# A change to a kernel

A Trainium2 kernel in Tile. Each change is traced through the code before it is run; then its result is given, and at the end why.

## The inputs

From the reference program:

~~~python
D_MODEL = 1024
BATCH = 1
SEQ = 128
DEPTH = 1
DEC_BATCH = 1
DEC_SEQ = 512
PAST_LEN = 256
GRID_W = 64
HEAD_DIM = 64
MIX_A = D_MODEL // 2
MIX_B = D_MODEL // 4
MIX_C = D_MODEL - MIX_A - MIX_B
N_HEADS_A = MIX_A // (2 * HEAD_DIM)
KEY_DIM_B = HEAD_DIM
VAL_DIM_B = HEAD_DIM
N_HEADS_B = MIX_B // VAL_DIM_B
N_HEADS_C = MIX_C // HEAD_DIM
N_KV_C = N_HEADS_C // 2
GQA_GROUP = N_HEADS_C // N_KV_C
D_FF = 4 * D_MODEL
Q_BLOCK = 128
CHUNK = 64
ROPE_THETA = 10000.0
ROPE_AXIS_PAIRS = HEAD_DIM // 4
ALPHA = (2 * DEPTH) ** 0.25
BETA = (8 * DEPTH) ** -0.25
LN_EPS = 1e-6
RMS_EPS = 1e-6
F_MIN = 1e-6
PROJ_SIZES = (MIX_A, MIX_A, MIX_A,
              N_HEADS_B * KEY_DIM_B, N_HEADS_B * KEY_DIM_B,
              N_HEADS_B * KEY_DIM_B,
              N_HEADS_B * VAL_DIM_B, N_HEADS_B * VAL_DIM_B,
              MIX_C, N_KV_C * HEAD_DIM, N_KV_C * HEAD_DIM)
N_IN = sum(PROJ_SIZES)
kernel_name = 'hybrid_diffusion_diffattn_hgrn2_gqa_step'
~~~

The reference program's inputs, by name, type and shape:

~~~text
x_prompt: float32 [1, 128, 1024]
x_sample: float32 [1, 512, 1024]
cache_a_k: float32 [1, 1, 256, 4, 2, 64]
cache_a_v: float32 [1, 1, 256, 4, 128]
cache_c_k: float32 [1, 1, 256, 2, 64]
cache_c_v: float32 [1, 1, 256, 2, 64]
state_b_fwd: float32 [1, 1, 4, 64, 64]
state_b_bwd: float32 [1, 1, 4, 64, 64]
c: float32 [1, 1024]
c_ctx: float32 [1024]
w_ada: float32 [1, 1024, 6144]
b_ada: float32 [1, 6144]
w_in: float32 [1, 1024, 3328]
w_out: float32 [1, 1024, 1024]
lam_q1: float32 [1, 64]
lam_k1: float32 [1, 64]
lam_q2: float32 [1, 64]
lam_k2: float32 [1, 64]
subln_g: float32 [1, 128]
lb_logits_fwd: float32 [1, 256]
lb_logits_bwd: float32 [1, 256]
gnorm_g: float32 [1, 64]
qnorm_g: float32 [1, 64]
knorm_g: float32 [1, 64]
ln1_g: float32 [1, 1024]
ln1_b: float32 [1, 1024]
ln2_g: float32 [1, 1024]
ln2_b: float32 [1, 1024]
w_ff1: float32 [1, 1024, 4096]
w_ff2: float32 [1, 4096, 1024]
~~~

## The kernel

This version passes the check below. Parts that the changes do not touch are left out, as marked.

~~~python
import itertools
import math
from contextlib import ExitStack
import numpy as np
import concourse.bass as bass
import concourse.tile as tile
from concourse import mybir
from concourse._compat import with_exitstack
F32 = mybir.dt.float32
F32R = mybir.dt.float32r
U8 = mybir.dt.uint8
AF = mybir.ActivationFunctionType
# ... lines 13 to 15 left out
P = 128
D = 1024
NK = D // P
NTOK = 640
NT = NTOK // P
NLAT = 512
NPAST = 256
NKEY = NLAT + NPAST
NKC = NKEY // P
HD = 64
# ... lines 26 to 29 left out
HALF = NTOK // 2
ALPHA = 2.0 ** 0.25
LAM_INIT = 0.8 - 0.6 * math.exp(0.0)
# ... lines 33 to 39 left out
GMAX = 3 * P
NWS = 5
NWR = 2
COL_QA, COL_KA, COL_VA = 0, 512, 1024
COL_QB, COL_FF, COL_FB, COL_IB = 1536, 1792, 2048, 2304
COL_C = 2816
def f32(ap):
    return ap.bitcast(F32)
@with_exitstack
# ... lines 49 to 72 stand in the diff
    G.memset(one, 1.0)
    xh = ctile("xh", [P, NK, NTOK], F32R)
    xl = ctile("xl", [P, NK, NTOK], F32R)
    def split(hi, lo, src):
        A.copy(hi, src)
        V.tensor_tensor(lo, src, f32(hi), op=ALU.subtract)
    def wslots(name, src, cols, kper, row0=0, nslot=None, queue=None):
        n = sum(w for _, w in cols)
        nslot = nslot or NK // kper
        out = []
        for s in range(nslot):
            raw = wp.tile([P, kper * n], F32, tag="wr", name=f"{name}_r{s}", bufs=NWR)
            lo = wp.tile([P, kper * n], F32R, tag="wl", name=f"{name}_l{s}", bufs=NWS)
            hi = wp.tile([P, kper * n], F32R, tag="wh", name=f"{name}_h{s}", bufs=NWS)
            lv = lo.rearrange("p (k n) -> p k n", n=n)
            rv = raw.rearrange("p (k n) -> p k n", n=n)
            off = 0
            r0 = row0 + s * kper * P
            for c0, w in cols:
                (queue or nc.sync).dma_start(
                    rv[:, :, off : off + w],
                    src[r0 : r0 + kper * P, c0 : c0 + w].rearrange("(k p) n -> p k n", p=P),
                )
                off += w
            split(hi, lo, raw)
            hv = hi.rearrange("p (k n) -> p k n", n=n)
            for k in range(kper):
                out.append((hv[:, k, :], lv[:, k, :]))
        return out
    def mm3(ps, s, m, start, stop):
        PE.matmul(ps, s[0], m[0], start=start, stop=False)
        PE.matmul(ps, s[0], m[1], start=False, stop=False)
        PE.matmul(ps, s[1], m[0], start=False, stop=stop)
    def xcols(k, c0, n):
        return (xh[:, k, c0 : c0 + n], xl[:, k, c0 : c0 + n])
    cs = ctile("cs", [P, NK, P], F32R)
    def ada_rows(pool_ps, r, name, parts, c0s):
        n = 2 * P
        off = 0
        for c0, w in c0s:
            nc.gpsimd.dma_start(r[4:5, off : off + w], T["b_ada"][:, c0 : c0 + w])
            off += w
        ps = pool_ps(name)
        for k in range(NK):
            PE.matmul(ps[:, :n], cs[:, k, :], parts[k][0], start=(k == 0), stop=False)
            PE.matmul(ps[:, :n], cs[:, k, :], parts[k][1], start=False, stop=(k == NK - 1))
        A.copy(r[0:4, :], ps[0:4, :n])
        return r
    masks = ctile("masks", [P, 6, P], U8)
    sc1 = ctile("sc1", [P, NK, 2])
# ... lines 123 to 129 stand in the diff
    mixed = mixed_pool.tile([P, NK, NTOK], F32, tag="mixed", name="mixed")
    ib = mixed[:, 0:2, :].rearrange("p a (b c) -> p (a b c)", c=P).rearrange("p (t v) -> p t v", v=256)
    gb = mixed[:, 2:4, :].rearrange("p a (b c) -> p (a b c)", c=P).rearrange("p (t v) -> p t v", v=256)
    ob = mixed[:, 6:8, :].rearrange("p a (b c) -> p (a b c)", c=P).rearrange("p (t v) -> p t v", v=256)
# ... lines 134 to 161 stand in the diff
                    nc.sync.dma_start(
                        raw[:, :, i, :],
                        T["w_ada"][s * 512 : (s + 1) * 512, c0 : c0 + P].rearrange("(k p) n -> p k n", p=P),
# ... lines 165 to 184 stand in the diff
                for k in range(4):
                    parts.append((hi[:, k].rearrange("p a b -> p (a b)"), lo[:, k].rearrange("p a b -> p (a b)")))
            r = ada_rows(lambda nm: pp.tile([P, 512], F32, tag="ada", name=f"psada_{nm}"),
                         sp.tile([5, 2 * P], F32, tag="adar", name=f"adar{j}", bufs=2),
# ... lines 189 to 204 stand in the diff
        for t in range(NT):
            A.copy(ib[:, t, :], acc[t][:, 0:256])
            V.tensor_copy(gb[:, t, :], acc[t][:, 256:512])
    p1 = big.enter_context(tc.tile_pool(name="p1", bufs=1, reuse_waits="tile"))
    pps = big.enter_context(tc.tile_pool(name="p1ps", bufs=2, space=PSUM, reuse_waits="tile"))
    def ps_mm(name):
        return pps.tile([P, 512], F32, tag="mm", name=name, bufs=2)
    def ps_o(name):
        return pps.tile([P, 512], F32, tag="o", name=name, bufs=2)
    def ps_s(name):
        return pps.tile([P, 1024], F32, tag="s", name=name, bufs=2)
    def p1t(tag, shape, dtype=F32, bufs=1, name=None):
        return p1.tile(shape, dtype, tag=tag, name=name or tag, bufs=bufs)
# ... lines 218 to 230 left out
    for i, nm in enumerate(("lam_q1", "lam_k1", "lam_q2", "lam_k2")):
# ... lines 232 to 236 left out
    A.activation(lam[:, 0:2], lam[:, 0:2], AF.Exp)
    V.tensor_tensor(lam[:, 2:3], lam[:, 0:1], lam[:, 1:2], op=ALU.subtract)
    V.tensor_scalar_add(lam[:, 2:3], lam[:, 2:3], LAM_INIT)
    A.activation(lam[:, 3:4], lam[:, 2:3], AF.Abs)
    V.tensor_scalar_max(lam[:, 3:4], lam[:, 3:4], 1.0)
    V.reciprocal(lam[:, 4:5], lam[:, 3:4])
    V.tensor_tensor(lam[:, 5:6], lam[:, 2:3], lam[:, 4:5], op=ALU.mult)
    V.tensor_scalar(lam[:, 5:6], lam[:, 5:6], -1.0, None, op0=ALU.mult)
    V.tensor_tensor(lam[:, 6:7], lam[:, 4:5], lam[:, 4:5], op=ALU.mult)
    V.tensor_scalar(lam[:, 6:7], lam[:, 6:7], EPS, LN_FLOOR, op0=ALU.mult, op1=ALU.max)
# ... lines 247 to 257 stand in the diff
    V.tensor_tensor(lbt[:, 3, :], lbt[:, 2, :], lbt[:, 2, :], op=ALU.subtract)
    V.tensor_scalar(lbt[:, 4, :], lbt[:, 3, :], -1.0, 1.0, op0=ALU.mult, op1=ALU.add)
    def halves(ps):
        return ps.rearrange("p (a b) -> p a b", a=2)[:, :, 0:HALF]
    def hv(t):
        return t.rearrange("p (a b) -> p a b", a=2)
    def fm_gemm(ps, wk, c0):
        for k in range(NK):
            h, l = wk[k][0][:, c0 : c0 + P], wk[k][1][:, c0 : c0 + P]
            for st, mv, first, last in ((h, xh, True, False), (h, xl, False, False), (l, xh, False, True)):
                for a in range(2):
                    PE.matmul(ps[:, a * 512 : a * 512 + HALF], st, mv[:, k, a * HALF : (a + 1) * HALF],
                              start=first and k == 0, stop=last and k == NK - 1)
    def sigmoid_(t):
        A.activation(t, t, AF.Exp, scale=-1.0)
        A.activation(t, t, AF.Ln, bias=one)
# ... lines 274 to 280 stand in the diff
        sigmoid_(x)
        V.tensor_scalar(x, x, lbt[:, 4, h : h + 1], lbt[:, 3, h : h + 1], op0=ALU.mult, op1=ALU.add)
        V.tensor_scalar_max(x, x, F_MIN)
        V.tensor_scalar(k, x, -1.0, 1.0, op0=ALU.mult, op1=ALU.add)
        A.activation(x, x, AF.Ln)
        V.tensor_tensor_scan(b[0:HD], scanm[0:HD], x[0:HD], 0.0, op0=ALU.mult, op1=ALU.add)
        V.tensor_tensor_scan(b[HD:P, ::-1], scanm[HD:P], x[HD:P, ::-1], 0.0, op0=ALU.mult, op1=ALU.add)
        bk[h], bb[h] = k, b
    def fb_chunk(i):
# ... lines 290 to 292 left out
        wk = wslots(f"wfb{i}", T["w_in"], cols, 4)
# ... lines 294 to 298 left out
    def qb_chunk():
        wk = wslots("wqb", T["w_in"], ((COL_QB, 256),), 4)
        for j in range(2):
# ... lines 302 to 307 left out
            bq.append(q)
    lq, lk = {}, {}
    for i, L in enumerate(LEVELS):
        lqk = p1t(("u0", "u1", "u2", "u10")[i], [P, 2, GMAX], name=f"b_lqk{L}")
        G.memset(lqk, 0.0)
        lq[L], lk[L] = lqk[:, 0, :], lqk[:, 1, :]
    def mrep(i, n):
# ... lines 315 to 326 stand in the diff
        nc.gpsimd.dma_start(st[0:HD, 1, :], T["state_b_fwd"][h])
        nc.gpsimd.dma_start(st[HD:P, NT - 1, :], T["state_b_bwd"][h])
        bc = b.rearrange("p (c t) -> p c t", t=P)
        A.activation(dec[0:HD], bc[0:HD, :, P - 1], AF.Exp)
        A.activation(dec[HD:P], bc[HD:P, :, 0], AF.Exp)
        A.activation(qhat, b, AF.Exp)
        V.tensor_tensor(qhat, qhat, q, op=ALU.mult)
        khts = []
        for c0, ncg in GROUPS:
            n = ncg * P
            t0 = c0 * P
# ... lines 338 to 344 stand in the diff
                                bc[r, c0 : c0 + ncg, e : e + 1].to_broadcast([HD, ncg, P]), op=ALU.subtract)
            A.activation(kh[:, 0:n], kh[:, 0:n], AF.Exp, scale=-1.0)
            V.tensor_tensor(kh[:, 0:n], kh[:, 0:n], kv, op=ALU.mult)
            pt = ps_o(f"pskht{h}{c0}")
            for c in range(ncg):
                PE.transpose(pt[:, c * P : (c + 1) * P], kh[:, c * P : (c + 1) * P], ident)
            kht = p1t("b_kht", [P, GMAX], bufs=2, name=f"b_kht{h}{c0}")
            A.copy(kht[:, 0:n], pt[:, 0:n])
            khts.append(kht)
            def level_mm(dst, kt, qt, rows_=slice(0, P)):
# ... lines 355 to 401 left out
        for (c0, ncg), kht in zip(GROUPS, khts):
# ... lines 403 to 414 left out
        po = ps_o(f"psob{h}")
# ... lines 416 to 421 left out
    def b_final():
# ... lines 423 to 430 left out
        A.activation(ss, ss, AF.Ln, scale=1.0 / HD, bias=eps)
        A.activation(ss, ss, AF.Exp, scale=-0.5)
        V.tensor_tensor(o4, o4, ss.rearrange("p (g o) -> p g o", o=1).to_broadcast([P, NT * NHB, HD]), op=ALU.mult)
        V.tensor_tensor(o4, o4, gng.rearrange("p (o v) -> p o v", o=1).to_broadcast([P, NT * NHB, HD]), op=ALU.mult)
        V.tensor_scalar_max(sq, g1, X_FLOOR)
        sigmoid_(sq)
        V.tensor_tensor(sq, sq, g1, op=ALU.mult)
        V.tensor_tensor(o1, o1, sq, op=ALU.mult)
        for i in range(2):
            pt = ps_s(f"psbt{i}")
# ... lines 441 to 458 stand in the diff
        g = Grp()
        g.name = name
        g.ck = p1t("b_kht", [P, 2, P], bufs=2, name=f"ck{name}")
# ... lines 462 to 472 stand in the diff
        g.kl = p1t("a_kl", [P, NKEY], F32R, name=f"kl{g.name}")
        for lo, n, srcs in ((0, NLAT, [z[:, g.kcol : g.kcol + P] for z in g.z[1:]]),
                            (NLAT, NPAST, [g.ck[:, 0, :], g.ck[:, 1, :]])):
            pk = ps_o(f"psk{g.name}{lo}")
            for i, s in enumerate(srcs):
                PE.transpose(pk[:, i * P : (i + 1) * P], s, ident)
            for m in range(2):
                r = slice(m * HD, (m + 1) * HD)
                for r2 in (slice(0, HD), slice(HD, P)):
                    A.copy(g.kd[m][r2, lo : lo + n], pk[r, 0:n])
                V.tensor_tensor(g.kl[r, lo : lo + n], pk[r, 0:n], f32(g.kd[m][r, lo : lo + n]), op=ALU.subtract)
    def queries(g, pairs):
        g.q = {}
        for j, (col, ms) in enumerate(pairs):
# ... lines 487 to 489 left out
            for hf, (tag, m) in enumerate(ms):
                qt = p1t(("a_q0", "a_q1", "b_k0", "b_k1")[tag], [P, NLAT], F32R, name=f"q{g.name}{tag}")
                src = pq[hf * HD : (hf + 1) * HD, :]
# ... lines 493 to 505 left out
    def softmax_map(g, tag, t, sm, col, name):
        qt, m = g.q[tag]
        ps = ps_s(f"pss{name}")
        qs = slice((t - 1) * P, t * P)
        r = slice(m * HD, (m + 1) * HD)
        for lo, n in ((0, 512), (512, 256)):
            PE.matmul(ps[:, lo : lo + n], qt[:, qs], g.kd[m][:, lo : lo + n], start=True, stop=False)
            PE.matmul(ps[:, lo : lo + n], qt[r, qs], g.kl[r, lo : lo + n], start=False, stop=True)
        nm = p1t("a_nm", [P, 1], bufs=4, name=f"nm{name}")
        V.tensor_reduce(nm, ps[:, 0:NKEY], axis=AX.X, op=ALU.max, negate=True)
        pr = p1t(f"u{next(p_count) % 3}", [P, NKEY], name=f"p{name}")
# ... lines 517 to 528 stand in the diff
            mm3(po, (g.vh[:, c, :], g.vl[:, c, :]), (h, l), c == 0, c == NKC - 1)
    pt_count = itertools.count()
    p_count = itertools.count()
    def pt_tiles(name):
        i = next(pt_count) % 2
        return [[p1t(f"u{4 + 4 * i + 2 * j + s}", [P, 3, 256], F32R, name=f"t{j}{s}{name}") for s in range(2)]
                for j in range(2)]
    def a_gemm(h):
        g = new_grp(f"A{h}", T["cache_a_k"][:, h * P : (h + 1) * P], T["cache_a_v"][:, h * P : (h + 1) * P])
        g.kcol = P
        wk = wslots(f"wa{h}", T["w_in"], [(c + h * P, P) for c in (COL_QA, COL_KA, COL_VA)], 2)
        for t in range(NT):
            ps = ps_mm(f"psA{h}{t}")
# ... lines 542 to 557 stand in the diff
        A.activation(sq[:, 0:n], po, AF.Square)
        pm = ps_o(f"psms{h}{c0}")
        PE.matmul(pm[:, 0:n], onesn, sq[:, 0:n], start=True, stop=True)
        A.activation(sq[:, 0:n], pm[:, 0:n], AF.Ln, bias=epsA)
        A.activation(sq[:, 0:n], sq[:, 0:n], AF.Exp, scale=-0.5)
        V.scalar_tensor_tensor(mixed[:, h, c0 : c0 + n], po, subc, sq[:, 0:n], op0=ALU.mult, op1=ALU.mult)
    def a_ctx(g, h):
        ps = ps_s(f"pscs{h}").rearrange("p (m k) -> p m k", m=2)
        for m in range(2):
            r = slice(m * HD, (m + 1) * HD)
            PE.matmul(ps[:, m, 0:P], g.cqk[r, 0, :], g.cqk[r, 2, :], start=True, stop=True)
        nm = p1t("a_cnm", [P, 2], bufs=2, name=f"cnm{h}")
        sm = p1t("a_csm", [P, 2], bufs=2, name=f"csm{h}")
        V.tensor_reduce(nm, ps[:, :, 0:P], axis=AX.X, op=ALU.max, negate=True)
        pr = p1t("b_b0", [P, 512], name=f"cp{h}")
# ... lines 573 to 575 left out
        V.reciprocal(sm, sm)
        V.tensor_tensor(sm, sm, cvec, op=ALU.mult)
        V.tensor_scalar(pr[:, P : 2 * P], pr[:, P : 2 * P], sm[:, 1:2], None, op0=ALU.mult)
        V.scalar_tensor_tensor(pr[:, 0:P], pr[:, 0:P], sm[:, 0:1], pr[:, P : 2 * P], op0=ALU.mult, op1=ALU.add)
        pt = ps_o(f"psct{h}")
        PE.transpose(pt[:, 0:P], pr[:, 0:P], ident)
        A.copy(pr[:, 2 * P : 3 * P], pt[:, 0:P])
        po = ps_o(f"psco{h}")
        PE.matmul(po[:, 0:P], g.z[0][:, 2 * P : 3 * P], pr[:, 2 * P : 3 * P], start=True, stop=True)
        a_norm(po[:, 0:P], P, h, 0)
# ... lines 586 to 608 stand in the diff
        wk = wslots("wc", T["w_in"], ((COL_C, 512),), 2)
        for t in range(NT):
            ps = ps_mm(f"psC{t}")
            for k in range(NK):
                mm3(ps, xcols(k, t * P, P), wk[k], k == 0, k == NK - 1)
            sq = p1t("tmp", [P, GMAX], bufs=3, name=f"csq{t}")
            ss = p1t("c_ss", [P, 6], bufs=2, name=f"css{t}")
            A.activation(sq, ps[:, 0:384], AF.Square)
            V.tensor_reduce(ss, sq.rearrange("p (g v) -> p g v", v=HD), axis=AX.X, op=ALU.add)
# ... lines 618 to 627 stand in the diff
                            ss.rearrange("p (g o) -> p g o", o=1).to_broadcast([P, 6, HD]), op=ALU.mult)
            for lo, n, gg in ((0, 4, qng), (256, 2, kng)):
                zz = zn[:, lo : lo + n * HD].rearrange("p (g v) -> p g v", v=HD)
                V.tensor_tensor(zz, zz, gg.rearrange("p (o v) -> p o v", o=1).to_broadcast([P, n, HD]), op=ALU.mult)
            if t == 0:
                A.copy(z[:, 384:512], ps[:, 384:512])
# ... lines 634 to 643 stand in the diff
        for j in range(4):
            n = j // 2
            r = slice(n * HD, (n + 1) * HD)
            PE.matmul(ps[:, n, (j % 2) * P : (j % 2 + 1) * P], g.cqs[j][r, :], g.cqk[r, 2, :], start=True, stop=True)
        nm = p1t("c_cnm", [P, 4])
        sm = p1t("c_csm", [P, 4])
        V.tensor_reduce(nm.rearrange("p (n m) -> p n m", n=2), ps[:, :, 0:256].rearrange("p n (m k) -> p n m k", m=2), axis=AX.X, op=ALU.max, negate=True)
        pr = p1t("b_b0", [P, 512], name="cpC")
        for j in range(4):
            A.activation(pr[:, j * P : (j + 1) * P], ps[:, j // 2, (j % 2) * P : (j % 2 + 1) * P], AF.Exp, bias=nm[:, j : j + 1],
                         accum_out=sm[:, j : j + 1])
        V.reciprocal(sm, sm)
        pv = pr.rearrange("p (m k) -> p m k", m=4)
        V.tensor_tensor(pv, pv, sm.rearrange("p (m o) -> p m o", o=1).to_broadcast([P, 4, P]), op=ALU.mult)
        pt = ps_o("pscct")
        for j in range(4):
            PE.transpose(pt[:, j * P : (j + 1) * P], pr[:, j * P : (j + 1) * P], ident)
        A.copy(pr, pt)
        po = ps_o("pscco")
        PE.matmul(po, g.z[0][:, 384:512], pr, start=True, stop=True)
        for j in range(4):
# ... lines 665 to 671 stand in the diff
        pc = ps_o("pscC")
        for i, c in enumerate((0, P, 256)):
            PE.transpose(pc[:, i * P : (i + 1) * P], g.z[0][:, c : c + P], ident)
        A.copy(g.cqk[:, 2, :], pc[:, 256:384])
        A.mul(g.cqk[0:HD, 0, :], pc[0:HD, 0:P], QSCALE)
        A.mul(g.cqk[0:HD, 1, :], pc[HD:P, 0:P], QSCALE)
        A.mul(cq[HD:P, 0, :], pc[0:HD, P : 2 * P], QSCALE)
        A.mul(cq[HD:P, 1, :], pc[HD:P, P : 2 * P], QSCALE)
        g.cqs = [g.cqk[:, 0, :], g.cqk[:, 1, :], cq[:, 0, :], cq[:, 1, :]]
# ... lines 681 to 707 stand in the diff
        if add_one:
            V.tensor_scalar_add(dst[:, k0 : k0 + 2, :], pv, 1.0)
        else:
            V.tensor_copy(dst[:, k0 : k0 + 2, :], pv)
    def ada_r(c0, getps, r):
        wk = wslots(f"wad{c0}", T["w_ada"], ((c0, 256),), 4)
        return ada_rows(lambda nm: getps(f"psada{nm}"), r, f"c{c0}", wk, ((c0, 256),))
    def ada_bcast(r, p0, dst, off, getps, name):
        pm = getps(f"psab{name}{off}")
        for v in range(2):
            PE.matmul(pm[:, v * 256 : (v + 1) * 256], sel[p0 : p0 + 5, v * P : (v + 1) * P], r, start=True, stop=True)
        for v in range(2):
            A.copy(dst[v][:, off : off + 256], pm[:, v * 256 : (v + 1) * 256])
# ... lines 721 to 723 left out
    fb_chunk(1)
    b_head(1)
    ga = [a_gemm(0)]
    b_head(2)
    b_head(3)
    b_final()
    a_attn(ga[0], 0)
    for h in range(1, NHA):
        ga.append(a_gemm(h))
        a_attn(ga[h], h)
        if h == 1:
            for i in range(4):
                ada_cols(3 * D + i * 256, sh2, 2 * i, False)
        if h == 2:
            for i in range(4):
                ada_cols(4 * D + i * 256, sc2, 2 * i, True)
    gc = c_gemm()
    for i in range(4):
        ada_r(2 * D + i * 256, ps_mm, g1rows[32 * i : 32 * i + 5, :])
    c_attn(gc)
# ... lines 744 to 751 stand in the diff
            split(xh[:, k, lo : lo + n], xl[:, k, lo : lo + n], mixed[:, k, lo : lo + n])
    big.close()
    xnp = ctx.enter_context(tc.tile_pool(name="xnp", bufs=1, reuse_waits="tile"))
    xn = xnp.tile([P, NT, D], F32, tag="xn", name="xn")
    for t in range(NT):
        nc.gpsimd.dma_start(xn[:, t, :], T["x_prompt"] if t == 0 else T["x_sample"][(t - 1) * P : t * P, :])
# ... lines 758 to 763 left out
    rowp = ctx.enter_context(tc.tile_pool(name="rowp", bufs=1, reuse_waits="tile"))
# ... lines 765 to 770 left out
    def small(tag, shape, name, bufs=2):
        return rowp.tile(shape, F32, tag=tag, name=name, bufs=bufs)
    def residual(t, n, ps, grow, alpha):
        sl = slice(n * 512, (n + 1) * 512)
        g = grow[1 if t == 0 else 0]
        tmp = small("t2k", [P, 512], f"rt{alpha}{t}{n}", 3)
        V.tensor_tensor(tmp, ps, g, op=ALU.mult)
        if alpha is None:
# ... lines 779 to 793 stand in the diff
            pt = ps_f(f"psh{t}{q}")
            for k in range(4):
                kk = q * 4 + k
                PE.transpose(pt[:, k * P : (k + 1) * P], xn[:, t, kk * P : (kk + 1) * P], ident)
# ... lines 798 to 805 stand in the diff
    torder = (0, 1, 2, 3, 4)
    for n in range(2):
        g1r = gate_rows(g1rows, "g1", n)
        wk = wslots(f"wo{n}", T["w_out"], ((n * 512, 512),), 2)
        for t in torder:
            ps = ps_f(f"pswo{n}{t}")
# ... lines 812 to 819 stand in the diff
        for q in range(2):
            r = htile(f"{nm}{q}")[:, 0:512]
            nc.gpsimd.dma_start(r, T[nm][:, q * 512 : (q + 1) * 512].to_broadcast([P, 512]))
            out.append(r)
        return out
    l1 = [row_halves("ln1_g"), row_halves("ln1_b")]
    for q in range(2):
        for i in range(2):
            A.mul(l1[i][q], l1[i][q], ALPHA)
    hid = []
    def ff1_unit(i, a, wk, j):
        ps = ps_f(f"psf{i}{a}")
        for k in range(NK):
            h, l = wk[k][0][:, j * P : (j + 1) * P], wk[k][1][:, j * P : (j + 1) * P]
            sl = slice(a * HALF, (a + 1) * HALF)
# ... lines 835 to 840 left out
    for c in range(NF // 2):
        wk = wslots(f"wf{c}", T["w_ff1"], ((c * 256, 256),), 4)
# ... lines 843 to 852 left out
        if 2 <= c < 2 + NT:
            t = c - 2
            for q in range(2):
                sl = slice(q * 512, (q + 1) * 512)
# ... lines 857 to 861 left out
    for n in range(2):
# ... lines 863 to 865 left out
        for s in range(NF // 2):
            wk = wslots(f"wg{n}_{s}", T["w_ff2"], ((n * 512, 512),), 2, row0=s * 256, nslot=1)
            for j in range(2):
# ... lines 869 to 872 left out
                if i < last:
                    for t in range(NT):
                        ts_ = slice(t * P, (t + 1) * P)
                        mm3(acc[t], (hh[:, ts_], hl[:, ts_]), wk[j], i == 0, False)
        g2r = gate_rows(g1rows, "g2", n)
        if n == 1:
            l2 = [row_halves("ln2_g"), row_halves("ln2_b")]
        for t in range(NT):
            ts_ = slice(t * P, (t + 1) * P)
# ... lines 882 to 893 stand in the diff
    "x_prompt": (128, 1024), "x_sample": (512, 1024),
    "cache_a_k": (256, 512), "cache_a_v": (256, 512), "cache_c_k": (256, 128), "cache_c_v": (256, 128),
    "state_b_fwd": (4, 64, 64), "state_b_bwd": (4, 64, 64), "c": (8, 128), "c_ctx": (8, 128),
    "w_ada": (1024, 6144), "b_ada": (1, 6144), "w_in": (1024, 3328), "w_out": (1024, 1024),
    "lam_q1": (1, 64), "lam_k1": (1, 64), "lam_q2": (1, 64), "lam_k2": (1, 64), "subln_g": (1, 128),
    "lb_logits_fwd": (4, 64), "lb_logits_bwd": (4, 64), "gnorm_g": (1, 64), "qnorm_g": (1, 64),
# ... lines 900 to 908 left out
def _constants():
# ... lines 910 to 924 left out
    masks = np.stack(m, axis=1).astype(f).reshape(P, 6 * P)
    scanm = np.ones((P, NTOK), f)
    scanm[:, ::P] = 0.0
    sel = np.zeros((5, 2, P), f)
    sel[[0, 2, 4], 0] = 1.0
    sel[[1, 3, 4], 1] = 1.0
    return {"k_ident": np.eye(P, dtype=f), "k_rope_c": lay(cd), "k_rope_s": lay(sd), "k_masks": masks,
            "k_scanm": scanm, "k_sel": sel.reshape(5, 2 * P)}
def kernel(**inputs):
# ... lines 934 to 937 left out
    def add(name, a):
# ... lines 939 to 947 left out
    for name, shape, _ in _OUTS:
# ... lines 949 to 953 left out
~~~

## The check

Each version is built for the chip and then run in the instruction-level simulator with its race detector on. The run must end, and the outputs must be finite and agree with the reference within bounds. A version can fail by a data race, a semaphore race, a deadlock, NaN or inf, wrong values, a read of memory that it has not written, or a refusal by the build. The simulator fills memory that was never written with NaN and refuses most reads of bytes that still belong to an earlier tile. Tile gives a tile its slot at its first write; tiles of one tag take their slots in the order in which the code first writes them, while other ready work may be reordered; a deadlock over slots is found when the kernel is built.

## Change 1, to the kernel above

~~~diff
--- before.py
+++ after.py
@@ -49,24 +49,14 @@
 def hybrid_layer_kernel(ctx: ExitStack, tc: tile.TileContext, T):
     nc = tc.nc
     V, A, G, PE = nc.vector, nc.scalar, nc.gpsimd, nc.tensor
+    A.preload_act_table_set("natural_log_exp_and_others")
     const = ctx.enter_context(tc.tile_pool(name="const", bufs=1))
     wp = ctx.enter_context(tc.tile_pool(name="wp", bufs=NWS))
     def ctile(name, shape, dtype=F32):
         return const.tile(shape, dtype, tag=name, name=name)
     ident = ctile("ident", [P, P])
-    rows = ctile("rowsin", [37, P])
     sel = ctile("sel", [P, 2 * P])
     g1rows = ctile("g1rows", [P, 2 * P])
-    nc.sync.dma_start(rows[0:8, :], T["c"])
-    nc.sync.dma_start(rows[8:16, :], T["c_ctx"])
-    nc.sync.dma_start(ident, T["k_ident"])
-    nc.gpsimd.dma_start(rows[16:24, :], T["ln1_g8"])
-    nc.gpsimd.dma_start(rows[24:32, :], T["ln1_b8"])
-    nc.gpsimd.dma_start(rows[32:33, :], T["subln_g"])
-    nc.gpsimd.dma_start(rows[33:37, 0:HD], T["lb_logits_fwd"])
-    nc.gpsimd.dma_start(rows[33:37, HD:P], T["lb_logits_bwd"])
-    for i in range(4):
-        nc.gpsimd.dma_start(sel[32 * i : 32 * i + 5, :], T["k_sel"])
     eps = ctile("eps", [P, 1])
     one = ctile("one", [P, 1])
     G.memset(eps, EPS)
@@ -123,7 +113,7 @@
     sh1 = ctile("sh1", [P, NK, 2])
     sc2 = ctile("sc2", [P, NK, 2])
     sh2 = ctile("sh2", [P, NK, 2])
-    colc = ctile("colc", [P, 37])
+    colc = ctile("colc", [P, 21])
     selc = sel[0:5].rearrange("p (v m) -> p v m", v=2)[:, :, 0]
     big = ctx.enter_context(ExitStack())
     mixed_pool = big.enter_context(tc.tile_pool(name="mixp", bufs=1))
@@ -134,28 +124,31 @@
     with ExitStack() as sctx:
         sp = sctx.enter_context(tc.tile_pool(name="startsb", bufs=1, reuse_waits="tile"))
         pp = sctx.enter_context(tc.tile_pool(name="startps", bufs=1, space=PSUM, reuse_waits="tile"))
+        crow = sp.tile([16, P], F32, tag="crow", name="crow")
+        rows = sp.tile([21, P], F32, tag="rows", name="rows")
+        nc.sync.dma_start(crow[0:8, :], T["c"])
+        nc.scalar.dma_start(crow[8:16, :], T["c_ctx"])
+        nc.scalar.dma_start(ident, T["k_ident"])
+        for i in range(4):
+            nc.gpsimd.dma_start(sel[32 * i : 32 * i + 5, :], T["k_sel"])
+        zc = sp.tile([P, NK * P], F32, tag="zc", name="zc")
+        G.memset(zc, 0.0)
         ps0 = pp.tile([P, 512], F32, tag="misc", name="ps_rows")
-        PE.transpose(ps0[:, 0:37], rows, ident[0:37, 0:37])
-        V.tensor_copy(colc, ps0[:, 0:37])
+        PE.transpose(ps0[:, 0:16], crow, ident[0:16, 0:16])
         sil = sp.tile([P, 16], F32, tag="sil", name="sil")
         sg = sp.tile([P, 16], F32, tag="sg", name="sg")
-        A.activation(sg, colc[:, 0:16], AF.Exp, scale=-1.0)
+        A.activation(sg, ps0[:, 0:16], AF.Exp, scale=-1.0)
         V.tensor_scalar_add(sg, sg, 1.0)
         V.reciprocal(sg, sg)
-        V.tensor_tensor(sil, colc[:, 0:16], sg, op=ALU.mult)
-        zc = sp.tile([P, NK * P], F32, tag="zc", name="zc")
-        G.memset(zc, 0.0)
-        A.copy(cs.rearrange("p a b -> p (a b)"), zc)
+        V.tensor_tensor(sil, ps0[:, 0:16], sg, op=ALU.mult)
+        V.tensor_copy(cs.rearrange("p a b -> p (a b)"), zc)
         silv = sil.rearrange("p (v k) -> p k v", v=2)
         V.tensor_copy(cs[:, :, 0:2], silv)
         V.tensor_tensor(cs[:, :, 2:4], silv, f32(cs[:, :, 0:2]), op=ALU.subtract)
-        mf = sp.tile([P, 6 * P], F32, tag="mf", name="mf")
-        nc.gpsimd.dma_start(mf, T["k_masks"])
-        G.tensor_copy(masks.rearrange("p a b -> p (a b)"), mf)
         def ada_load(j):
             parts = []
             for s in range(2):
-                raw = sp.tile([P, 4, 2, P], F32, tag="adar0", name=f"adaw{j}_{s}", bufs=4)
+                raw = sp.tile([P, 4, 2, P], F32, tag="adar0", name=f"adaw{j}_{s}", bufs=8)
                 lo = sp.tile([P, 4, 2, P], F32R, tag="adal", name=f"adal{j}_{s}", bufs=4)
                 hi = sp.tile([P, 4, 2, P], F32R, tag="adah", name=f"adah{j}_{s}", bufs=4)
                 for i, c0 in enumerate((D + j * P, j * P)):
@@ -165,20 +158,39 @@
                     )
                 parts.append((hi, lo, raw))
             return parts
-        xt = []
-        ada_next = ada_load(0)
-        for t in range(NT):
-            x_t = sp.tile([P, D], F32, tag=f"x{t}", name=f"x{t}")
-            nc.sync.dma_start(x_t, T["x_prompt"] if t == 0 else T["x_sample"][(t - 1) * P : t * P, :])
-            xt.append(x_t)
-        wgi = None
+        def x_load(j):
+            x_j = sp.tile([P, NT, P], F32, tag="x", name=f"x{j}", bufs=4)
+            csl = slice(j * P, (j + 1) * P)
+            nc.sync.dma_start(x_j[:, 0, :], T["x_prompt"][:, csl])
+            nc.sync.dma_start(x_j[:, 1:NT, :], T["x_sample"][:, csl].rearrange("(t p) n -> p t n", p=P))
+            return x_j
+        ahead = 3
+        ada_q, x_q = [], []
+        for j in range(ahead):
+            ada_q.append(ada_load(j))
+            x_q.append(x_load(j))
         acc = [pp.tile([P, 512], F32, tag=f"acc{t}", name=f"acc{t}") for t in range(NT)]
+        w01 = []
         for j in range(NK):
-            ada = ada_next
-            if j == 0:
-                w01 = wslots("wib", T["w_in"], ((COL_IB, 512),), 2)
-            if j + 1 < NK:
-                ada_next = ada_load(j + 1)
+            ada, x_j = ada_q[j], x_q[j]
+            if j % 2 == 0:
+                w01 += wslots(f"wib{j}", T["w_in"], ((COL_IB, 512),), 2, row0=j * P, nslot=1)
+            if j + ahead < NK:
+                ada_q.append(ada_load(j + ahead))
+                x_q.append(x_load(j + ahead))
+            if j == 2:
+                nc.gpsimd.dma_start(rows[0:8, :], T["ln1_g8"])
+                nc.gpsimd.dma_start(rows[8:16, :], T["ln1_b8"])
+                nc.gpsimd.dma_start(rows[16:17, :], T["subln_g"])
+                nc.gpsimd.dma_start(rows[17:21, 0:HD], T["lb_logits_fwd"])
+                nc.gpsimd.dma_start(rows[17:21, HD:P], T["lb_logits_bwd"])
+                mf = sp.tile([P, 6 * P], F32, tag="mf", name="mf")
+                nc.gpsimd.dma_start(mf, T["k_masks"])
+                G.tensor_copy(masks.rearrange("p a b -> p (a b)"), mf)
+            if j == 6:
+                ps1 = pp.tile([P, 512], F32, tag="misc", name="ps_rows1")
+                PE.transpose(ps1[:, 0:21], rows, ident[0:21, 0:21])
+                V.tensor_copy(colc, ps1[:, 0:21])
             parts = []
             for hi, lo, raw in ada:
                 split(hi, lo, raw)
@@ -189,16 +201,16 @@
                          f"s{j}", parts, ((D + j * P, P), (j * P, P)))
             px = pp.tile([P, 512], F32, tag="xt", name=f"psx{j}")
             for t in range(1, NT):
-                PE.transpose(px[:, (t - 1) * P : t * P], xt[t][:, j * P : (j + 1) * P], ident)
+                PE.transpose(px[:, (t - 1) * P : t * P], x_j[:, t, :], ident)
             pm = pp.tile([P, 512], F32, tag="misc", name=f"psm{j}")
-            PE.transpose(pm[:, 0:P], xt[0][:, j * P : (j + 1) * P], ident)
+            PE.transpose(pm[:, 0:P], x_j[:, 0, :], ident)
             PE.matmul(pm[:, P : P + 2], r[:, 0:P], selc, start=True, stop=True)
             PE.matmul(pm[:, P + 2 : P + 4], r[:, P : 2 * P], selc, start=True, stop=True)
             V.tensor_scalar_add(sc1[:, j, :], pm[:, P : P + 2], 1.0)
             V.tensor_copy(sh1[:, j, :], pm[:, P + 2 : P + 4])
             xm = sp.tile([P, NTOK], F32, tag="xm", name=f"xm{j}", bufs=2)
-            V.tensor_scalar(xm[:, 0:P], pm[:, 0:P], sc1[:, j, 1:2], sh1[:, j, 1:2], op0=ALU.mult, op1=ALU.add)
-            V.tensor_scalar(xm[:, P:NTOK], px, sc1[:, j, 0:1], sh1[:, j, 0:1], op0=ALU.mult, op1=ALU.add)
+            A.activation(xm[:, 0:P], pm[:, 0:P], AF.Identity, scale=sc1[:, j, 1:2], bias=sh1[:, j, 1:2])
+            A.activation(xm[:, P:NTOK], px, AF.Identity, scale=sc1[:, j, 0:1], bias=sh1[:, j, 0:1])
             split(xh[:, j, :], xl[:, j, :], xm)
             for t in range(NT):
                 mm3(acc[t], xcols(j, t * P, P), w01[j], j == 0, j == NK - 1)
@@ -247,11 +259,11 @@
     cvec = lam[:, 4:6]
     epsA = lam[:, 6:7]
     subc = p1t("subc", [P, 1])
-    V.tensor_scalar(subc, colc[:, 32:33], 1.0 - LAM_INIT, None, op0=ALU.mult)
+    V.tensor_scalar(subc, colc[:, 16:17], 1.0 - LAM_INIT, None, op0=ALU.mult)
     onesn = p1t("onesn", [P, P])
     G.memset(onesn, 1.0 / P)
     lbt = p1t("lbt", [P, 5, NHB])
-    V.tensor_tensor(lbt[:, 0, :], colc[:, 33:37], colc[:, 33:37], op=ALU.subtract)
+    V.tensor_tensor(lbt[:, 0, :], colc[:, 17:21], colc[:, 17:21], op=ALU.subtract)
     A.activation(lbt[:, 0, :], lbt[:, 0, :], AF.Exp)
     V.reciprocal(lbt[:, 1, :], lbt[:, 0, :])
     V.tensor_tensor(lbt[:, 2, :], lbt[:, 0, :], lbt[:, 1, :], op=ALU.mult)
@@ -274,7 +286,7 @@
         A.activation(t, t, AF.Exp, scale=-1.0)
     bk, bb = {}, {}
     def gates(h, ps):
-        x = p1t("b_xs", [P, NTOK], name=f"b_xs{h}")
+        x = p1t(("b_xs", "a_vh")[h % 2], [P, NTOK], name=f"b_xs{h}")
         k = p1t(f"b_k{h % 2}", [P, NTOK], name=f"b_k{h}")
         b = p1t(f"b_b{h % 2}", [P, NTOK], name=f"b_b{h}")
         V.tensor_scalar_max(hv(x), halves(ps), X_FLOOR)
@@ -315,12 +327,12 @@
         return masks[:, i : i + 1, :].to_broadcast([P, n, P])
     def b_head(h):
         k, b = bk[h], bb[h]
-        q = p1t("u6", [P, NTOK], name=f"b_q2{h}")
+        q = p1t(("u6", "a_kd0")[h % 2], [P, NTOK], name=f"b_q2{h}")
         src = bq[h // 2][(h % 2) * HD : (h % 2 + 1) * HD, :]
         A.copy(q[0:HD], src)
         A.copy(q[HD:P], src)
-        att = p1t("u7", [P, NTOK], name=f"b_att{h}")
-        qhat = p1t("u8", [P, NTOK], name=f"b_qh{h}")
+        att = p1t(("u7", "a_kd1")[h % 2], [P, NTOK], name=f"b_att{h}")
+        qhat = p1t(("u8", "a_kl")[h % 2], [P, NTOK], name=f"b_qh{h}")
         dec = p1t("b_dec", [P, NT], bufs=2, name=f"b_dec{h}")
         st = p1t("b_st", [P, NT, HD], name=f"b_st{h}")
         stn = p1t("b_stn", [P, HD], bufs=2, name=f"b_stn{h}")
@@ -338,7 +350,7 @@
             sl = slice(t0, t0 + n)
             av = att[:, sl].rearrange("p (c t) -> p c t", t=P)
             qv, kv, bv = q[:, sl], k[:, sl], b[:, sl]
-            kq = p1t("u9", [P, 2, GMAX], name=f"b_kq{h}{c0}")
+            kq = p1t(("u9", "a_vl")[h % 2], [P, 2, GMAX], name=f"b_kq{h}{c0}")
             kh, q8 = kq[:, 0, :], kq[:, 1, :]
             for r, e in ((slice(0, HD), P - 1), (slice(HD, P), 0)):
                 V.tensor_tensor(kh[r, 0:n].rearrange("p (c t) -> p c t", t=P), bc[r, c0 : c0 + ncg, :],
@@ -441,18 +453,16 @@
             for t in range(NT):
                 PE.transpose(pt[:, t * P : (t + 1) * P], ob[:, t, i * P : (i + 1) * P], ident)
             A.copy(mixed[:, 4 + i, :], pt[:, 0:NTOK])
-    def rope(dst, src, t, nh, name):
+    def rope(dst, src, tmp, t, nh):
         def br(tab):
             return tab[:, t : t + 1, :].to_broadcast([P, nh, HD])
-        tmp = p1t("tmp", [P, GMAX], bufs=3, name=f"a_rt{name}")
-        tv = tmp[:, 0 : nh * HD]
         V.tensor_tensor(dst.rearrange("p (h d) -> p h d", d=HD), src.rearrange("p (h d) -> p h d", d=HD),
                         br(rope_c), op=ALU.mult)
-        V.tensor_tensor(tv.rearrange("p (h i two) -> p h i two", h=nh, two=2),
+        V.tensor_tensor(tmp.rearrange("p (h i two) -> p h i two", h=nh, two=2),
                         src.rearrange("p (h i two) -> p h i two", h=nh, two=2)[:, :, :, ::-1],
                         rope_s[:, t : t + 1, :].rearrange("p o (i two) -> p o i two", two=2).to_broadcast([P, nh, 32, 2]),
                         op=ALU.mult)
-        V.tensor_tensor(dst, dst, tv, op=ALU.add)
+        V.tensor_tensor(dst, dst, tmp, op=ALU.add)
     class Grp:
         pass
     def new_grp(name, ck, cv):
@@ -462,11 +472,13 @@
         g.cv = p1t("b_kht", [P, 2, P], bufs=2, name=f"cv{name}")
         nc.gpsimd.dma_start(g.ck, ck.rearrange("(c p) n -> p c n", p=P))
         nc.gpsimd.dma_start(g.cv, cv.rearrange("(c p) n -> p c n", p=P))
-        g.vh = p1t("a_vh", [P, NKC, P], F32R, name=f"vh{name}")
-        g.vl = p1t("a_vl", [P, NKC, P], F32R, name=f"vl{name}")
         g.z = []
         return g
-    def v_cache(g):
+    def values(g):
+        g.vh = p1t("a_vh", [P, NKC, P], F32R, name=f"vh{g.name}")
+        g.vl = p1t("a_vl", [P, NKC, P], F32R, name=f"vl{g.name}")
+        for t in range(4):
+            split(g.vh[:, t, :], g.vl[:, t, :], g.z[1 + t][:, g.vcol : g.vcol + P])
         split(g.vh[:, 4:6, :], g.vl[:, 4:6, :], g.cv)
     def keys(g):
         g.kd = [p1t(f"a_kd{m}", [P, NKEY], F32R, name=f"kd{m}{g.name}") for m in range(2)]
@@ -517,12 +529,12 @@
         A.activation(pr, ps[:, 0:NKEY], AF.Exp, bias=nm, accum_out=sm[:, col : col + 1])
         return pr
     def transpose_p(pr, th, tl, i, name):
-        pt = ps_s(f"pst{name}")
-        for c in range(NKC):
-            PE.transpose(pt[:, c * P : (c + 1) * P], pr[:, c * P : (c + 1) * P], ident)
-        pv = pt[:, 0:NKEY].rearrange("p (c t) -> p c t", t=P)
         for s in range(2):
-            split(th[s][:, :, i * P : (i + 1) * P], tl[s][:, :, i * P : (i + 1) * P], pv[:, 3 * s : 3 * s + 3, :])
+            pt = ps_o(f"pst{name}{s}")
+            for c in range(3):
+                PE.transpose(pt[:, c * P : (c + 1) * P], pr[:, (3 * s + c) * P : (3 * s + c + 1) * P], ident)
+            split(th[s][:, :, i * P : (i + 1) * P], tl[s][:, :, i * P : (i + 1) * P],
+                  pt[:, 0:384].rearrange("p (c t) -> p c t", t=P))
     def av(po, g, th, tl):
         for c in range(NKC):
             h, l = th[c // 3][:, c % 3, :], tl[c // 3][:, c % 3, :]
@@ -542,16 +554,16 @@
             for k in range(NK):
                 mm3(ps[:, 0:384], xcols(k, t * P, P), wk[k], k == 0, k == NK - 1)
             if t == 0:
-                z = p1t("a_zc", [P, 512], name=f"zA{h}{t}")
+                z = p1t("a_zc", [P, 512], bufs=2, name=f"zA{h}{t}")
                 A.copy(z[:, 0:384], ps[:, 0:384])
                 nc.gpsimd.dma_start(T["new_a_k"][:, h * P : (h + 1) * P], z[:, P : 2 * P])
                 nc.gpsimd.dma_start(T["new_a_v"][:, h * P : (h + 1) * P], z[:, 2 * P : 3 * P])
             else:
-                z = p1t("a_z", [P, 384], bufs=4, name=f"zA{h}{t}")
-                rope(z[:, 0:256], ps[:, 0:256], t - 1, 4, f"A{h}{t}")
-                split(g.vh[:, t - 1, :], g.vl[:, t - 1, :], ps[:, 256:384])
+                z = p1t("a_z", [P, 512], bufs=4, name=f"zA{h}{t}")
+                rope(z[:, 0:256], ps[:, 0:256], z[:, 256:512], t - 1, 4)
+                A.copy(z[:, 256:384], ps[:, 256:384])
             g.z.append(z)
-        v_cache(g)
+        g.vcol = 256
         return g
     def a_norm(po, n, h, c0):
         sq = p1t("b_b1", [P, 256], name=f"sq{h}{c0}")
@@ -586,23 +598,43 @@
     def a_attn(g, h):
         queries(g, [(0, ((2 * (h % 2), 0), (2 * (h % 2) + 1, 1)))])
         keys(g)
+        values(g)
         ctx_qk(g, (0,), P)
         a_ctx(g, h)
+        units = []
         for pr_i in range(2):
-            th, tl = pt_tiles(f"A{h}{pr_i}")
             for i in range(2):
-                t = 1 + 2 * pr_i + i
-                nm = f"A{h}{t}"
-                sm = p1t("a_sm", [P, 2], bufs=3, name=f"sm{nm}")
-                pr = [softmax_map(g, 2 * (h % 2) + m, t, sm, m, f"{nm}{m}") for m in range(2)]
-                V.reciprocal(sm, sm)
-                V.tensor_tensor(sm, sm, cvec, op=ALU.mult)
-                A.mul(pr[1], pr[1], sm[:, 1:2])
-                V.scalar_tensor_tensor(pr[0], pr[0], sm[:, 0:1], pr[1], op0=ALU.mult, op1=ALU.add)
-                transpose_p(pr[0], th, tl, i, nm)
+                units.append(a_unit(g, h, pr_i, i))
+        pipeline(units)
+    def a_unit(g, h, pr_i, i):
+        t = 1 + 2 * pr_i + i
+        nm = f"A{h}{t}"
+        def s1():
+            sm = p1t("a_sm", [P, 2], bufs=3, name=f"sm{nm}")
+            pr = [softmax_map(g, 2 * (h % 2) + m, t, sm, m, f"{nm}{m}") for m in range(2)]
+            V.reciprocal(sm, sm)
+            V.tensor_tensor(sm, sm, cvec, op=ALU.mult)
+            A.mul(pr[1], pr[1], sm[:, 1:2])
+            V.scalar_tensor_tensor(pr[0], pr[0], sm[:, 0:1], pr[1], op0=ALU.mult, op1=ALU.add)
+            return pr[0]
+        def s3(th, tl):
             po = ps_o(f"psav{h}{pr_i}")
             av(po[:, 0:256], g, th, tl)
             a_norm(po[:, 0:256], 256, h, P + pr_i * 256)
+        return s1, s3, i, nm
+    def pipeline(units):
+        prs, pts, tail = {}, {}, []
+        for n in range(len(units) + 2):
+            if n < len(units):
+                prs[n] = units[n][0]()
+            m = n - 1
+            if 0 <= m < len(units):
+                _, _, i, nm = units[m]
+                pts[m] = pt_tiles(nm) if i == 0 else pts[m - 1]
+                transpose_p(prs[m], pts[m][0], pts[m][1], i, nm)
+            m = n - 2
+            if 0 <= m < len(units) and units[m][2] == 1:
+                units[m][1](*pts[m])
     def c_gemm():
         g = new_grp("C", T["cache_c_k"], T["cache_c_v"])
         g.kcol = 256
@@ -618,10 +650,10 @@
             A.activation(ss, ss, AF.Ln, scale=1.0 / HD, bias=eps)
             A.activation(ss, ss, AF.Exp, scale=-0.5)
             if t == 0:
-                z = p1t("a_zc", [P, 512], name="zC0")
+                z = p1t("a_zc", [P, 512], bufs=2, name="zC0")
                 zn = z[:, 0:384]
             else:
-                z = p1t("a_z", [P, 384], bufs=4, name=f"zC{t}")
+                z = p1t("a_z", [P, 512], bufs=4, name=f"zC{t}")
                 zt = p1t("tmp", [P, GMAX], bufs=3, name=f"zn{t}")
                 zn = zt[:, 0:384]
             V.tensor_tensor(zn.rearrange("p (g v) -> p g v", v=HD), ps[:, 0:384].rearrange("p (g v) -> p g v", v=HD),
@@ -634,10 +666,11 @@
                 nc.gpsimd.dma_start(T["new_c_k"], z[:, 256:384])
                 nc.gpsimd.dma_start(T["new_c_v"], z[:, 384:512])
             else:
-                rope(z, zn, t - 1, 6, f"C{t}")
-                split(g.vh[:, t - 1, :], g.vl[:, t - 1, :], ps[:, 384:512])
+                rt = p1t("tmp", [P, GMAX], bufs=3, name=f"rt{t}")
+                rope(z[:, 0:384], zn, rt, t - 1, 6)
+                A.copy(z[:, 384:512], ps[:, 384:512])
             g.z.append(z)
-        v_cache(g)
+        g.vcol = 384
         return g
     def c_ctx(g):
         ps = ps_s("psccs").rearrange("p (n k) -> p n k", n=2)
@@ -665,7 +698,7 @@
             c_out(po[:, j * P : (j + 1) * P], j, 0, P)
     def c_out(po, j, c0, n):
         src = po[(j // 2) * HD : (j // 2 + 1) * HD, :]
-        V.tensor_copy(mixed[(j % 2) * HD : (j % 2 + 1) * HD, 6 + j // 2, c0 : c0 + n], src)
+        A.copy(mixed[(j % 2) * HD : (j % 2 + 1) * HD, 6 + j // 2, c0 : c0 + n], src)
     def c_ctx_qk(g):
         cqk = p1t("b_xs", [P, 5, P], name="cqkC")
         g.cqk, cq = cqk[:, 0:3, :], cqk[:, 3:5, :]
@@ -681,27 +714,30 @@
     def c_attn(g):
         queries(g, [(0, ((0, 0), (1, 0))), (P, ((2, 1), (3, 1)))])
         keys(g)
+        values(g)
         c_ctx_qk(g)
         c_ctx(g)
-        for pr_i in range(2):
-            for j in range(4):
-                th, tl = pt_tiles(f"C{pr_i}{j}")
-                for i in range(2):
-                    t = 1 + 2 * pr_i + i
-                    nm = f"C{t}{j}"
-                    sm = p1t("c_sm", [P, 1], bufs=3, name=f"sm{nm}")
-                    pr = softmax_map(g, j, t, sm, 0, nm)
-                    V.reciprocal(sm, sm)
-                    V.tensor_scalar(pr, pr, sm, None, op0=ALU.mult)
-                    transpose_p(pr, th, tl, i, nm)
-                po = ps_o(f"psavC{pr_i}{j}")
-                av(po[:, 0:256], g, th, tl)
-                c_out(po[:, 0:256], j, P + pr_i * 256, 256)
+        pipeline([c_unit(g, pr_i, j, i) for pr_i in range(2) for j in range(4) for i in range(2)])
+    def c_unit(g, pr_i, j, i):
+        t = 1 + 2 * pr_i + i
+        nm = f"C{t}{j}"
+        def s1():
+            sm = p1t("c_sm", [P, 1], bufs=3, name=f"sm{nm}")
+            pr = softmax_map(g, j, t, sm, 0, nm)
+            V.reciprocal(sm, sm)
+            A.mul(pr, pr, sm)
+            return pr
+        def s3(th, tl):
+            po = ps_o(f"psavC{pr_i}{j}")
+            av(po[:, 0:256], g, th, tl)
+            c_out(po[:, 0:256], j, P + pr_i * 256, 256)
+        return s1, s3, i, nm
     def ada_cols(c0, dst, k0, add_one):
         wk = wslots(f"wad{c0}", T["w_ada"], ((c0, 256),), 4)
         r = const.tile([5, 2 * P], F32, tag="adar", name=f"adar{c0}")
-        ada_rows(lambda nm: ps_mm(f"psada{nm}"), r, f"c{c0}", wk, ((c0, 256),))
-        pm = ps_o(f"psac{c0}")
+        pm = ps_mm(f"psada{c0}")
+        ada_rows(lambda nm: pm, r, f"c{c0}", wk, ((c0, 256),))
+        pm = pm[:, 256:260]
         for i in range(2):
             PE.matmul(pm[:, 2 * i : 2 * i + 2], r[:, i * P : (i + 1) * P], selc, start=True, stop=True)
         pv = pm[:, 0:4].rearrange("p (a b) -> p a b", b=2)
@@ -744,8 +780,8 @@
     a2 = ctile("a2", [P, NK, 2])
     b2 = ctile("b2", [P, NK, 2])
     for v in range(2):
-        V.tensor_tensor(a2[:, :, v], sc2[:, :, v], colc[:, 16:24], op=ALU.mult)
-        V.tensor_tensor(b2[:, :, v], sc2[:, :, v], colc[:, 24:32], op=ALU.mult)
+        V.tensor_tensor(a2[:, :, v], sc2[:, :, v], colc[:, 0:8], op=ALU.mult)
+        V.tensor_tensor(b2[:, :, v], sc2[:, :, v], colc[:, 8:16], op=ALU.mult)
     V.tensor_tensor(b2, b2, sh2, op=ALU.add)
     for lo, n in ((0, 384), (384, 256)):
         for k in range(NK):
@@ -779,15 +815,22 @@
             V.tensor_tensor(xn[:, t, sl], xn[:, t, sl], tmp, op=ALU.add)
         else:
             V.scalar_tensor_tensor(xn[:, t, sl], xn[:, t, sl], alpha, tmp, op0=ALU.mult, op1=ALU.add)
-    def normalize(t, tagn):
-        bs = small("bs", [P, 2, 6], f"bs{tagn}{t}")
-        mv = small("mv", [P, 2], f"mv{tagn}{t}")
-        for n in range(2):
-            V.bn_stats(bs[:, n, :], xn[:, t, n * 512 : (n + 1) * 512])
-        V.bn_aggr(mv, bs)
+    stats = {}
+    def half_stats(t, n, tagn):
+        if n == 0:
+            stats[t] = rowp.tile([P, 2, 6], F32, tag=f"bs{t}", name=f"bs{tagn}{t}")
+        V.bn_stats(stats[t][:, n, :], xn[:, t, n * 512 : (n + 1) * 512])
+    def mean_rstd(t, tagn):
+        mv = small("mv", [P, 3], f"mv{tagn}{t}")
+        V.bn_aggr(mv[:, 0:2], stats[t])
         A.activation(mv[:, 1:2], mv[:, 1:2], AF.Ln, bias=eps)
         A.activation(mv[:, 1:2], mv[:, 1:2], AF.Exp, scale=-0.5)
-        V.tensor_scalar(xn[:, t, :], xn[:, t, :], mv[:, 0:1], mv[:, 1:2], op0=ALU.subtract, op1=ALU.mult)
+        V.tensor_scalar(mv[:, 2:3], mv[:, 0:1], -1.0, None, op0=ALU.mult)
+        return mv[:, 2:3], mv[:, 1:2]
+    def normalize(t):
+        nmu, rstd = mean_rstd(t, "a")
+        V.tensor_tensor(nmu, nmu, rstd, op=ALU.mult)
+        A.activation(xn[:, t, :], xn[:, t, :], AF.Identity, scale=rstd, bias=nmu)
     def to_h2(t):
         v = 1 if t == 0 else 0
         for q in range(2):
@@ -798,8 +841,8 @@
             h2 = small("t2k", [P, 4, P], f"h2{t}{q}", 3)
             for k in range(4):
                 kk = q * 4 + k
-                V.tensor_scalar(h2[:, k, :], pt[:, k * P : (k + 1) * P], a2[:, kk, v : v + 1], b2[:, kk, v : v + 1],
-                                op0=ALU.mult, op1=ALU.add)
+                A.activation(h2[:, k, :], pt[:, k * P : (k + 1) * P], AF.Identity,
+                             scale=a2[:, kk, v : v + 1], bias=b2[:, kk, v : v + 1])
             ksl = slice(q * 4, (q + 1) * 4)
             split(xh[:, ksl, t * P : (t + 1) * P], xl[:, ksl, t * P : (t + 1) * P], h2)
     torder = (1, 2, 0, 3, 4)
@@ -812,8 +855,9 @@
             for k in range(NK):
                 mm3(ps, xcols(k, t * P, P), wk[k], k == 0, k == NK - 1)
             residual(t, n, ps, g1r, ALPHA)
+            half_stats(t, n, "a")
             if n == 1:
-                normalize(t, "a")
+                normalize(t)
                 to_h2(t)
     def row_halves(nm):
         out = []
@@ -882,12 +926,13 @@
             for i in range(last, NF):
                 mm3(acc[t], (xh[:, i % 8, ts_], xl[:, i % 8, ts_]), wall[i], False, i == NF - 1)
             residual(t, n, acc[t], g2r, None)
+            half_stats(t, n, "b")
             if n == 1:
-                normalize(t, "b")
+                nmu, rstd = mean_rstd(t, "b")
                 for q in range(2):
                     sl = slice(q * 512, (q + 1) * 512)
-                    V.tensor_tensor(xn[:, t, sl], xn[:, t, sl], l2[0][q], op=ALU.mult)
-                    V.tensor_tensor(xn[:, t, sl], xn[:, t, sl], l2[1][q], op=ALU.add)
+                    V.scalar_tensor_tensor(xn[:, t, sl], xn[:, t, sl], nmu, l2[0][q], op0=ALU.add, op1=ALU.mult)
+                    V.scalar_tensor_tensor(xn[:, t, sl], xn[:, t, sl], rstd, l2[1][q], op0=ALU.mult, op1=ALU.add)
                     dst = T["y_prompt"] if t == 0 else T["y_sample"][(t - 1) * P : t * P, :]
                     nc.sync.dma_start(dst[:, sl], xn[:, t, sl])
 _SHAPES = {
~~~

### Trace

1. The diff, in order.
- Start: activation table preload; `rows` leaves const and its loads move; `colc` shrinks to 21 columns.
- Start block: new `crow`, `rows`, `x_load` (tag `x`, bufs 4); `adar0` goes to 8 buffers; `ps_rows1` joins PSUM tag `misc`; `xm` moves to activations.
- `subc` and `lbt` take new `colc` columns.
- `gates` and `b_head`: odd heads use `a_vh`, `a_kd0`, `a_kd1`, `a_kl`, `a_vl`.
- `rope`: scratch is passed in.
- `new_grp` loses `vh`/`vl`; `v_cache` becomes `values`, called from `a_attn` and `c_attn`.
- `transpose_p` uses two `o` tiles instead of one `s` tile.
- `a_z` grows to 512 columns; `a_zc` gets 2 buffers.
- Attention becomes `a_unit`/`c_unit` plus `pipeline`.
- `ada_cols` reuses its `mm` bank, columns 256:260.
- `a2`/`b2` take `colc` 0:16; `half_stats`, `mean_rstd`, `normalize`, `to_h2` and the final scaling are rewritten.

2. Column numbering. `rows` holds ln1_g in 0:8, ln1_b in 8:16, subln in row 16 and the logits in 17:21. The readers take `colc[:, 0:8]`, `8:16`, `16:17`, `17:21`. Row 16 is 128 wide, and each logit load fills 64 columns of 17:21, so all 21 by 128 values are written before `PE.transpose(ps1[:, 0:21], rows, ...)` at j = 6. The numbering matches.

3. Start loop. `ahead = 3`, so x0 to x2 and three ada loads go first. At j = 0 load 3 is added: four `x` tiles in 4 slots, and 8 raw `adar0` tiles in 8. At j = 1 load 4 waits for x0, whose readers are trip 0's transposes, which need nothing from load 4. At j = 7 nothing is loaded. `adal`/`adah` are first written by `split`, two per trip in 4 slots. `w01` gets two entries per even j, so `w01[7]` exists from j = 6. PSUM is misc, xt, ada and five acc, 8 banks. `misc` runs ps_rows, psm0 to psm5, ps_rows1, psm6, psm7, each read before the next is first written. Does `sil` read PSUM illegally? It has one PSUM input and one SBUF input, which is legal.

4. Space at start, in bytes. Startsb: crow 512, rows 512, zc 4096, sil and sg 128, adar0 32768, adal and adah 32768, x 10240, mf 3072, adar 2048, xm 5120; that is 91264. Const from printed lines: ident, sel, g1rows 2560; xh and xl 40960; cs 4096; masks 768; the smaller tiles about 1500; about 49884. wp is 12 times 4096 = 49152; mixed is 20480. The sum is 210780 against about 208 KiB from the Trainium skill's SBUF page. It fits by about 2 KB on what is printed; left-out const tiles and padding could eat into that, so this remains open but unshown. `p1` grows by 2048 for `a_z` and 2048 for `a_zc`; its total cannot be formed.

5. `rope` for group A: source `ps[:, 0:256]`, scratch `z[:, 256:512]`, then `A.copy(z[:, 256:384], ps[:, 256:384])` overwrites the scratch after the add has read it; the overlap is in one tile, so the dependency is tracked. For C, scratch `rt` is [P, 384] with nh = 6, 384 columns. Both fit.

6. The moved values. Question: who now holds `b_kht` while group A0 waits? `new_grp` writes `g.ck` and `g.cv`, both tag `b_kht`, `bufs=2`, by DMA. The main sequence is `b_head(1)`, `ga = [a_gemm(0)]`, `b_head(2)`, `b_head(3)`, `b_final()`, `a_attn(ga[0], 0)`. Before the change, `a_gemm` ended with `v_cache(g)`, which read `g.cv`, so one of the two slots came free inside `a_gemm(0)`; `ck` kept the other until `keys(g)`. Now `g.cv` is read only in `values(g)` and `g.ck` only in `keys(g)`, both inside `a_attn(0)`.

7. Tag `b_kht` in order of first write: kht1.0, kht1.3, ckA0, cvA0, kht2.0, kht2.3, kht3.0, and so on. At kht2.0 both slots belong to ckA0 and cvA0. `A.copy(kht[:, 0:n], pt[:, 0:n])` for head 2 must wait for the last reader of ck or cv. With one free slot, as before, head 2 could pass group by group: kht2.0 fills it, its state work frees it, kht2.3 follows. With none, that has no start.

8. Can the scheduler pull the readers of `ck` ahead of head 2? They are `PE.transpose(pk..., s, ident)` with `pk = ps_o("pskA0512")`, tag `o`, 2 buffers. In that tag, `pskht20` comes first and cannot be released until kht2.0 is copied. Next is `pskht23` (GROUPS covers five chunks at most `GMAX` = 3 wide, so there are at least two), held likewise by kht2.3. Both `o` slots are then full, and psk tiles of A0 stand later in first-write order. The read of `ck` waits for kht2.0, which waits for `ck`.

9. Can the readers of `cv` go ahead instead? `split(g.vh[:, 4:6, :], g.vl[:, 4:6, :], g.cv)` is a copy into `vh` and a subtract into `vl`; the release needs both. `vh` has tag `a_vh`, last used by b_xs of head 3 in `fb_chunk(1)`, so it could be written early. `vl` has tag `a_vl`, one buffer, now shared with `kq` of odd heads: order kq1.0, kq1.3, kq3.0, kq3.3, vlA0. kq3.0 is released only after head 3's transposes of `kh` into `pskht30`, an `o` tile behind `pskht20` and `pskht23`. So `vl` waits for `pskht30`, that waits for the `o` slots, those wait for kht2.0, and kht2.0 waits for cv. This second way round closes into a cycle too.

10. Is some other reader able to break it? Nothing else printed reads ck or cv between `a_gemm(0)` and `a_attn(0)`, and `b_kht` has `bufs=2` in `b_head` and `new_grp` alike. The left-out lines of `b_head(2)` cannot release tiles owned by group A0.

11. Remaining places, briefly. `pipeline` for A: unit 0 makes its P tile, then unit 1, transposes lag by one, `s3` by two; `units[m][2] == 1` picks the odd ones, and pts[1] is pts[0]. `u0` to `u2` rotate through three tags: unit n takes two tiles, and the earlier unit's `pr[0]` is the third, freed by a transpose that needs only `o` slots. `ada_cols` puts its selector matmuls in the bank of the ada result after `stop`; columns 256:260 are disjoint from the rows already accumulated, so the cleared bits do no harm. The final scaling gives ((x - mu)·g)·rstd + b, which is the layer norm. `mv` has 3 columns, all written before being read.

12. Weighing. The space margin in step 4 is narrow but fits as printed. The slot cycle of steps 7 to 9 is fixed by first-write order, independent of scheduling, and both escape routes are shut: one by tag `o`, the other by the new sharing of `a_vl`. The forecast is a deadlock over slots, found when the kernel is built.

Verdict before the run: it deadlocks (chance of passing: 6 in 100).

### Result

The version deadlocked.

~~~text
DeadlockException: Deadlock detected!
Tile adar3328_2958 (needed by I-2960, InstDMACopy from kernel.py::103) is waiting for a slot of tag 'adar' of pool 'const' (bufs=1); all of that tag's slots are held by adar3072_2923.
Tile b_st3_1955 (needed by I-1957, InstDMACopy from kernel.py::339) is waiting for a slot of tag 'b_st' of pool 'p1' (bufs=1); all of that tag's slots are held by b_st2_1759.
Tile b_kht20_1775 (needed by I-1776, InstTensorCopy from kernel.py::364) is waiting for a slot of tag 'b_kht' of pool 'p1' (bufs=2); all of that tag's slots are held by ckA0_1568, cvA0_1569.
Tile psdg22_1918 (needed by I-1919, InstMatmult from kernel.py::368) is waiting for a slot of tag 'o' of pool 'p1ps' (bufs=2); all of that tag's slots are held by pskht20_1772, pskht22_1846.
Tile b_kq32_2037 (needed by I-2038, InstTensorTensor from kernel.py::356) is waiting for a slot of tag 'a_vl' of pool 'p1' (bufs=1); all of that tag's slots are held by b_kq30_1963.
Tile zA11_2539 (needed by I-2540, InstTensorTensor from kernel.py::459) is waiting for a slot of tag 'a_z' of pool 'p1' (bufs=4); all of that tag's slots are held by zA01_1658, zA02_1688, zA03_1718, zA04_1748.
Tile wad3072_h1_2919 (needed by I-2921, InstTensorCopy from kernel.py::67) is waiting for a slot of tag 'wh' of pool 'wp' (bufs=5); all of that tag's slots are held by wa1_h0_2455, wa1_h1_2463, wa1_h2_2471, wa1_h3_2479, wad3072_h0_2913.
Tile wad3328_r1_2952 (needed by I-2955, InstDMACopy from kernel.py::82) is waiting for a slot of tag 'wr' of pool 'wp' (bufs=2); all of that tag's slots are held by wad3072_r1_2917, wad3328_r0_2946.
Tile psA13_2574 (needed by I-2575, InstMatmult from kernel.py::93) is waiting for a slot of tag 'mm' of pool 'p1ps' (bufs=2); all of that tag's slots are held by psA11_2514, psA12_2544.
If the tiles on a line above must be live at the same time, raise bufs= for their tag or give some of them another tag.
  line 995, in kernel: with tile.TileContext(nc) as tc:
~~~

## Trying a fix

Steps 7 to 9 found it: `b_kht20_1775` waits while `ckA0_1568` and `cvA0_1569` hold both `b_kht` slots, `pskht20` and `pskht22` fill `o`, and `b_kq30_1963` holds `a_vl`. Repair: first-write both caches in `keys`, after head 3, without extra space.

~~~diff
--- before.py
+++ after.py
@@ -469,8 +469,5 @@
         g = Grp()
         g.name = name
-        g.ck = p1t("b_kht", [P, 2, P], bufs=2, name=f"ck{name}")
-        g.cv = p1t("b_kht", [P, 2, P], bufs=2, name=f"cv{name}")
-        nc.gpsimd.dma_start(g.ck, ck.rearrange("(c p) n -> p c n", p=P))
-        nc.gpsimd.dma_start(g.cv, cv.rearrange("(c p) n -> p c n", p=P))
+        g.cache = (ck, cv)
         g.z = []
         return g
@@ -482,4 +479,8 @@
         split(g.vh[:, 4:6, :], g.vl[:, 4:6, :], g.cv)
     def keys(g):
+        g.ck = p1t("b_kht", [P, 2, P], bufs=2, name=f"ck{g.name}")
+        g.cv = p1t("b_kht", [P, 2, P], bufs=2, name=f"cv{g.name}")
+        nc.gpsimd.dma_start(g.ck, g.cache[0].rearrange("(c p) n -> p c n", p=P))
+        nc.gpsimd.dma_start(g.cv, g.cache[1].rearrange("(c p) n -> p c n", p=P))
         g.kd = [p1t(f"a_kd{m}", [P, NKEY], F32R, name=f"kd{m}{g.name}") for m in range(2)]
         g.kl = p1t("a_kl", [P, NKEY], F32R, name=f"kl{g.name}")
~~~

The `b_kht` order becomes the tiles of heads 2 and 3, then `ckA0` and `cvA0`, so no B head waits for group A0. Each later group follows `values` of the one before. The patch adds no bytes and no live tile. The other waits in the message trail behind this cycle. What remains is a fault that the deadlock hid, such as a race, or a slot order in the new `pipeline`. Chance of passing: 84 in 100.

The patched version passed the check.

The run confirms that the build orders every tile and that the patched version passes; it was not run on a chip. The patch cures the fault. It gives up the load of group A0's caches before heads 2 and 3. Giving `ck` and `cv` their own tags would keep that early load for 2048 more bytes per partition, which no run tested. None of the hidden faults that the forecast feared appeared.

## Why change 1 failed

The deciding rule is the check's own: tiles of one tag are first written in code order, so a tile that waits for a slot holds back each later tile of its tag. Before the change, `v_cache(g)` at the end of `a_gemm` read `g.cv` and wrote a `vl` whose tag no B head shared, so one `b_kht` slot came free before `b_head(2)` needed it.

On a chip. The build stops while the instructions are being ordered, so no program exists and nothing reaches a chip.

The trace in hindsight. The forecast was right, and by the right cause. Steps 6 to 9 decided it.

False: steps 7 to 9 name "kht2.3", "pskht23" and "kq3.3". The message prints `pskht22` and `b_kq32`, so the second group starts at 2. `GROUPS` was left out, and the 3 was a guess. The message also prints `psdg22` as a tile of tag `o`, so a `psdg` tile of the first group probably stands between `pskht20` and `pskht22`, which step 8's "Next is `pskht23`" passes over; the lines that make it are left out.

False: step 11, "the earlier unit's `pr[0]` is the third". By `next(p_count) % 3`, unit 0 takes u0 and u1, and unit 1 takes u2 and u0, so unit 1's second tile is on the tag of unit 0's `pr[0]`. The transposes of unit 0 have to free it, and the run shows that they can.

Step 7's "its state work frees it" rested on left-out lines. The space doubt of step 4 is settled: the patched version keeps those tiles and builds.

To carry over. When a change moves the last reader of a tile to a later call, list the tag's first writes in code order and check whether a tile of the same tag, first written in between, must get a slot before that reader can run, and whether a slot is left for it. Follow each reader's own output tags too, since here `o` and `a_vl` shut both ways out.
